# A change to a kernel

A Trainium2 kernel in Tile for eight cores. Each change is traced through the code before it is run; then its result is given, and at the end why.

## The inputs

From the reference program:

~~~python
D_MODEL = 2048
BATCH = 1
SEQ = 256
DEPTH = 2
N_A_LAYERS = DEPTH // 2
N_B_LAYERS = DEPTH - N_A_LAYERS
EPS = 1e-6
GLA_HEADS = 4
GLA_DK = D_MODEL // 2
GLA_DV = D_MODEL
GLA_HK = GLA_DK // GLA_HEADS
GLA_HV = GLA_DV // GLA_HEADS
GLA_GATE_RANK = 16
GLA_GATE_TAU = 16.0
GLA_CHUNK = 64
GLA_IN = 2 * GLA_DK + 2 * GLA_DV + GLA_GATE_RANK
DIFF_HEAD_DIM = 128
DIFF_HEADS = D_MODEL // (2 * DIFF_HEAD_DIM)
DIFF_VDIM = 2 * DIFF_HEAD_DIM
DIFF_QK = DIFF_HEADS * 2 * DIFF_HEAD_DIM
DIFF_V = DIFF_HEADS * DIFF_VDIM
Q_BLOCK = 128
D_FF = -(-8 * D_MODEL // (3 * 256)) * 256
kernel_name = "yoco_gla_diffattn_hybrid"
_drawn_inputs = setup_float32
def setup_float32(seed: int = 0) -> dict:
    key = jax.random.key(0)
    ks = jax.random.split(key, 24)
    f32 = jnp.float32
    def w(k, shape, fan_in):
        return jax.random.normal(k, shape, f32) * (fan_in ** -0.5)
    def gain(k, shape):
        return 1.0 + 0.02 * jax.random.normal(k, shape, f32)
    return {
        "x": jax.random.normal(ks[0], (BATCH, SEQ, D_MODEL), f32),
        "gla_attn_norm": gain(ks[1], (N_A_LAYERS, D_MODEL)),
        "gla_w_in": w(ks[2], (N_A_LAYERS, D_MODEL, GLA_IN), D_MODEL),
        "gla_w_alpha2": w(ks[3], (N_A_LAYERS, GLA_GATE_RANK, GLA_DK), GLA_GATE_RANK),
        "gla_b_alpha": 0.1 * jax.random.normal(ks[4], (N_A_LAYERS, GLA_DK), f32),
        "gla_head_norm": gain(ks[5], (N_A_LAYERS, GLA_HV)),
        "gla_w_out": w(ks[6], (N_A_LAYERS, GLA_DV, D_MODEL), GLA_DV),
        "kv_norm": gain(ks[7], (D_MODEL,)),
        "w_kv": w(ks[8], (D_MODEL, DIFF_QK + DIFF_V), D_MODEL),
        "k_norm": gain(ks[9], (DIFF_HEAD_DIM,)),
        "diff_attn_norm": gain(ks[10], (N_B_LAYERS, D_MODEL)),
        "diff_w_q": w(ks[11], (N_B_LAYERS, D_MODEL, DIFF_QK), D_MODEL),
        "diff_q_norm": gain(ks[12], (N_B_LAYERS, DIFF_HEAD_DIM)),
        "diff_lambda_q1": 0.1 * jax.random.normal(ks[13], (N_B_LAYERS, DIFF_HEAD_DIM), f32),
        "diff_lambda_k1": 0.1 * jax.random.normal(ks[14], (N_B_LAYERS, DIFF_HEAD_DIM), f32),
        "diff_lambda_q2": 0.1 * jax.random.normal(ks[15], (N_B_LAYERS, DIFF_HEAD_DIM), f32),
        "diff_lambda_k2": 0.1 * jax.random.normal(ks[16], (N_B_LAYERS, DIFF_HEAD_DIM), f32),
        "diff_head_norm": gain(ks[17], (N_B_LAYERS, DIFF_VDIM)),
        "diff_w_out": w(ks[18], (N_B_LAYERS, DIFF_V, D_MODEL), DIFF_V),
        "ffn_norm": gain(ks[19], (DEPTH, D_MODEL)),
        "ffn_w_in": w(ks[20], (DEPTH, D_MODEL, 2 * D_FF), D_MODEL),
        "ffn_w_out": w(ks[21], (DEPTH, D_FF, D_MODEL), D_FF),
    }
def setup_float32(seed=0):
    import zlib
    import numpy as np
    out = dict(_drawn_inputs(seed))
    spreads = {}
    factors = {'gla_head_norm': 3.921,
     'kv_norm': 4.338,
     'k_norm': 5.731,
     'diff_attn_norm': 6.477,
     'diff_q_norm': 6.87,
     'diff_lambda_q1': 64.0,
     'diff_lambda_k1': 30.572,
     'diff_head_norm': 29.309,
     'ffn_norm': 2.838}
    for name, (base, spread) in spreads.items():
        noise = np.random.default_rng([zlib.crc32(name.encode()), seed]).standard_normal(out[name].shape)
        drawn = base * np.exp(spread * noise) if base else spread * noise
        out[name] = __import__('jax').numpy.asarray(drawn.astype(out[name].dtype))
    for name, factor in factors.items():
        out[name] = (out[name] * factor).astype(out[name].dtype)
    return out
def setup_inputs():
    return {k: jnp.asarray(v).astype(jnp.bfloat16) for k, v in setup_float32(0).items()}
~~~

## The kernel

This version passes the check below. Parts that the changes do not touch are left out, as marked.

~~~python
import math
import ml_dtypes
import numpy as np
import concourse.bass as bass
from concourse import mybir
BF = mybir.dt.bfloat16
F32 = mybir.dt.float32
F16 = mybir.dt.float16
ACT = mybir.ActivationFunctionType
ALU = mybir.AluOpType
PSUM = bass.MemoryType.PSUM
GROUP = [list(range(8))]
C8 = ("core_a", "core_b", "hbm")
EPS = 1e-6
LAMBDA_INIT = 0.8 - 0.6 * math.exp(-0.3)
FH = 704
HS = 2.0 ** -6
PLAN = [27, 35, 35, 35, 42, 42, 47, 48, 49, 49, 49, 52, 52, 54, 54, 54, 54, 54, 55, 67, 67, 67, 67, 67, 72, 72, 72, 72, 72, 72]
LNX = "natural_log_exp_and_others"
def input_shard_spec():
    return {
        "gla_w_alpha2": (None, None, ("core_a", "core_b")),
        "gla_b_alpha": (None, ("core_a", "core_b")),
        "gla_head_norm": (None, "hbm"),
        "gla_w_out": (None, None, C8),
        "kv_norm": (C8,),
        "diff_attn_norm": (None, C8),
        "diff_w_q": (None, None, C8),
        "diff_w_out": (None, None, C8),
        "ffn_norm": (None, C8),
    }
def kernel(tc, ins, outs):
    nc = tc.nc
    out = outs[0]
    pid = nc.sync.partition_id()
    V, S, T, G = nc.vector, nc.scalar, nc.tensor, nc.gpsimd
    bf = ml_dtypes.bfloat16
# ... lines 38 to 46 left out
    scan_m = np.tile((tt % 64 != 0).astype(np.float32)[None, :], (128, 1))
    slope = np.zeros((8, 128, 1), np.float32)
    slope[:, :, 0] = (2.0 ** (-8.0 * np.arange(1, 9) / 8.0))[:, None]
    tab_a = nc.inline_tensor(np.concatenate([np.eye(128, dtype=np.float32), cm, scan_m], axis=1).astype(bf), name="tab_a")
    tab_b = nc.inline_tensor(np.concatenate([nd.reshape(128, 384), mk.reshape(128, 384)], axis=1).astype(bf), name="tab_b")
    slope_t = nc.inline_tensor(slope, name="tab_slope")
    with (
        tc.tile_pool(name="const", bufs=1) as cp,
        tc.tile_pool(name="wts", bufs=14) as wp,
        tc.tile_pool(name="act", bufs=2) as ap,
        tc.tile_pool(name="recv", bufs=1) as rp,
        tc.tile_pool(name="mm", bufs=5, space=PSUM) as pmm,
        tc.tile_pool(name="sm", bufs=3, space=PSUM) as psm,
    ):
        S.preload_act_table_set(LNX)
        rx = [rp.tile([128, 8, 3, 128], F16, name=f"rx{t}") for t in range(2)]
        ry = [rp.tile([128, 8, 3, 128], F32, name=f"ry{t}") for t in range(2)]
        rh = [[rp.tile([128, 8, 4 - 2 * p, 128], F16, name=f"rh{t}{p}") for p in range(2)] for t in range(2)]
        r2 = [b[:].rearrange("p r j n -> p (r j n)")[:, 0:2560].bitcast(F16).rearrange("p (r j n) -> p r j n", r=8, j=5) for b in ry]
        ryb = [b[:].rearrange("p r j n -> p (r j n)")[:, 0:1024].bitcast(BF).rearrange("p (r j n) -> p r j n", r=8, j=2) for b in ry]
        bufs = rx + ry + rh[0] + rh[1]
        xf = [wp.tile([128, 2048], BF, tag="w", name="xf") for _ in range(2)]
        tabs = cp.tile([128, 3, 128], BF, name="tabs")
        for t in range(2):
            for h in range(2):
                nc.sync.dma_start(
                    out=xf[t][:, h * 1024:(h + 1) * 1024], in_=ins["x"][0, t * 128:(t + 1) * 128, h * 1024:(h + 1) * 1024]
                )
            if t == 0:
                nc.sync.dma_start(out=tabs[:].rearrange("p a b -> p (a b)"), in_=tab_a[:, :])
        ident = tabs[:, 0, :]
        VEC1 = [("gla_attn_norm", 16), ("gla_head_norm", 2)]
        VEC2 = [("ffn_norm", 4), ("kv_norm", 2), ("diff_attn_norm", 2), ("diff_head_norm", 2), ("k_norm", 1), ("diff_q_norm", 1),
                ("diff_lambda_q1", 1), ("diff_lambda_k1", 1), ("diff_lambda_q2", 1), ("diff_lambda_k2", 1)]
        col, ncol = {}, 0
        for n, w in VEC1 + VEC2:
            col[n] = ncol
            ncol += w
        vec = cp.tile([128, ncol], F32, name="vec")
        rows = [cp.tile([32, 128], BF, name=f"vrows{g}") for g in range(2)]
        def load_row(g, r, n, w, eng):
            if n == "ffn_norm":
                src = ins[n].rearrange("l (j p) -> (l j) p", p=128)
            else:
                src = (ins[n][:] if n in ("kv_norm", "k_norm") else ins[n][0]).rearrange("(j p) -> j p", p=128)
            return eng.dma_start(out=rows[g][r:r + w, :], in_=src)
        for n, w in VEC1:
            load_row(0, col[n], n, w, nc.scalar)
        wa2 = cp.tile([17, 256], BF, name="wa2")
        nc.scalar.dma_start(out=wa2[0:16, :], in_=ins["gla_w_alpha2"][0])
        nc.scalar.dma_start(out=wa2[16:17, :], in_=ins["gla_b_alpha"][0:1, :])
        def vc(n, j=0):
            return vec[:, col[n] + j:col[n] + j + 1]
        ROWS = [(0, 128), (128, 128), (256, 128), (384, 128), (512, 128), (640, 64)]
        queue, wt = [], {}
        def cols(src, c0, n, k0):
            a = src[k0 * 128:(k0 + 8) * 128, c0:c0 + n] if isinstance(c0, int) else src[k0 * 128:(k0 + 8) * 128, bass.ds(c0, n)]
            return a.rearrange("(k p) c -> p k c", p=128)
        def q_mat(key, src, c0):
            def load(h):
                w = wp.tile([128, 8, 256], BF, tag="w", name="w")
                wt[key].append(w)
                return nc.sync.dma_start(out=w[:], in_=cols(src, c0, 256, 8 * h))
            wt[key] = []
            for h in range(2):
                queue.append((key, 1.59, lambda h=h: load(h)))
        def q_any(key, cost, fn):
            queue.append((key, cost, fn))
        gin = ins["gla_w_in"][0]
        wa = cp.tile([128, 16, 16], BF, name="wa")
        xin = cp.tile([128, 2, 256], BF, name="xin")
        slp = cp.tile([128, 1], F32, name="slp")
        tbb = cp.tile([128, 2, 384], BF, name="tbb")
        hd = (pid // 2) * 256
        q_mat("k", gin, hd + 1024)
        q_any("wa", 0.9, lambda: nc.sync.dma_start(
            out=wa[:], in_=gin[:, 6144:6160].rearrange("(k p) c -> p k c", p=128), allow_slow_non_contiguous=True))
        q_mat("q", gin, hd)
        q_mat("v", gin, pid * 256 + 2048)
        q_mat("r", gin, pid * 256 + 4096)
        q_any("xin", 0.4, lambda: nc.sync.dma_start(
            out=xin[:], in_=ins["x"][0][:, bass.ds(pid * 256, 256)].rearrange("(t p) d -> p t d", p=128)))
        nrow2 = 0
        for n, w in VEC2:
            q_any("rows", 0.1, lambda n=n, w=w, r=nrow2: load_row(1, r, n, w, nc.sync))
            nrow2 += w
        q_any("slp", 0.1, lambda: nc.sync.dma_start(out=slp[:], in_=slope_t[bass.ds(pid, 1)].rearrange("o p f -> (o p) f")))
        q_mat("o", ins["gla_w_out"][0], 0)
        q_any("tbb", 0.6, lambda: nc.sync.dma_start(out=tbb[:].rearrange("p a b -> p (a b)"), in_=tab_b[:, :]))
        def q_ffn(l):
            src = ins["ffn_w_in"][l]
            for ch in range(2):
                q_mat(f"g{l}{ch}", src, pid * FH + 256 * ch)
                q_mat(f"u{l}{ch}", src, pid * FH + 5632 + 256 * ch)
            wt[f"l{l}"] = []
            for h in range(2):
                def alloc(h=h):
                    w = wp.tile([128, 8, 384], BF, tag="w6", name="w6", bufs=2)
                    wt[f"l{l}"].append(w)
                    return part(pid * FH + 512, 192, 0, h)
                def part(c0, n, off, h):
                    return nc.sync.dma_start(out=wt[f"l{l}"][h][:, :, off:off + n], in_=cols(src, c0, n, 8 * h))
                q_any(f"l{l}", 1.2, alloc)
                q_any(f"l{l}", 0.73, lambda h=h: part(pid * FH + 5632 + 640, 64, 192, h))
                q_any(f"l{l}", 0.8, lambda h=h: part(pid * FH + 5632 + 512, 128, 256, h))
            if l == 0:
                wo = ins["ffn_w_out"][0]
            else:
                wo = ins["ffn_w_out"][1][:, bass.ds(pid * 256, 256)].rearrange("(r f) c -> f r c", f=FH)
            for i, (r0, n) in enumerate(ROWS):
                def load(i=i, r0=r0, n=n):
                    w = wp.tile([128, 8, 256], BF, tag="w", name="w")
                    wt[f"o{l}{i}"] = w
                    if l == 0:
                        return nc.sync.dma_start(out=w[0:n].rearrange("p k c -> p (k c)"), in_=wo[bass.ds(pid * FH + r0, n), :])
                    return nc.sync.dma_start(out=w[0:n], in_=wo[r0:r0 + n])
                q_any(f"o{l}{i}", 1.59 if n == 128 else 0.8, load)
        wkv = ins["w_kv"]
        q_ffn(0)
        q_mat("dk", wkv, pid * 256)
        q_mat("dq", ins["diff_w_q"][0], 0)
        q_mat("dv", wkv, pid * 256 + 2048)
        q_mat("do", ins["diff_w_out"][0], 0)
        q_ffn(1)
        plan = iter(PLAN)
        gate, emitted, sends = [], [], []
        def emit_w():
            key, cost, fn = queue.pop(0)
            d = fn()
            for g in gate:
                tc.add_manual_dep(
                    d.ins, g, mybir.DependencyInfo(mybir.DependencyClass.Sync, mybir.DependencyReason.DATA), reason="exchange first"
                )
            gate.clear()
            emitted.append((key, cost, d.ins.name))
        def W(key):
            while any(k == key for k, _, _ in queue):
                emit_w()
            return wt.get(key)
        def MM(out_, lhs, rhs, **kw):
            T.matmul(out_, lhs, rhs, **kw)
        tabset = [LNX]
        def lnx():
            if tabset[0] != LNX:
                S.preload_act_table_set(LNX)
                tabset[0] = LNX
        def TR(out_, in_, idn):
            T.transpose(out_, in_, idn)
        def const(val, dt, name, w):
            t_ = cp.tile([128, w], dt, name=name)
            G.memset(t_[:], val)
            return t_
        eps = const(EPS, F32, "eps", 1)
        one = const(1.0, F32, "one", 1)
# ... lines 201 to 205 left out
        hs_t = [cp.tile([128, 6, 128], F16, name=f"hs{t}") for t in range(2)]
        at_t = [cp.tile([128, 128], F16, name=f"at{t}") for t in range(2)]
        al_t = [cp.tile([17, 128], F16, name=f"al{t}") for t in range(2)]
        for t in range(2):
            G.memset(al_t[t][:], 1.0)
            G.memset(at_t[t][:], 0.0)
            G.memset(hs_t[t][64:128, 5, :], 0.0)
        ident_f = cp.tile([128, 128], F32, name="ident_f")
        ident16 = cp.tile([128, 128], F16, name="ident16")
        V.tensor_copy(ident16[:], ident)
        V.tensor_copy(ident_f[:], ident)
        cmask = cp.tile([128, 128], mybir.dt.uint16, name="cmask")
        smask = cp.tile([128, 2, 128], F32, name="smask")
        bias = cp.tile([128, 3, 128], F32, name="bias")
        lprod = cp.tile([128, 2], F32, name="lprod")
        lam = cp.tile([128, 4], F32, name="lam")
        qg = cp.tile([128, 1], F32, name="qg")
        og = cp.tile([128, 2], F32, name="og")
        def mm_tile(name="mm"):
            return pmm.tile([128, 512], F32, tag="mm", name=name)
        def sm_tile(dt=F32, name="sm"):
            return psm.tile([128, 512 if dt == F32 else 1024], dt, tag="sm", name=name)
        def t1(shape=(128, 2, 128), dt=F32, name="t1"):
            return ap.tile(list(shape), dt, tag="t1", name=name, bufs=10)
        def th(shape=(128, 128), dt=F32, name="th"):
            return ap.tile(list(shape), dt, tag="th", name=name, bufs=12)
        def fl(a):
            return a[:].rearrange("p j n -> p (j n)")
        def rstd_of(ps, out_, n, epsc=None):
            l = ap.tile([128, 512], F32, tag="t2", name="lnt", bufs=3)
            if epsc is None:
                S.activation(l[:, 0:n], ps, ACT.Ln, bias=eps[:])
            else:
                V.tensor_tensor(l[:, 0:n], ps, epsc, ALU.add)
                S.activation(l[:, 0:n], l[:, 0:n], ACT.Ln)
            S.activation(out_, l[:, 0:n], ACT.Exp, scale=-0.5)
        def bc(a, n):
            return a.unsqueeze(1).broadcast_to([a.shape[0], n, a.shape[1]])
        def pj(a):
            return a.rearrange("p (j n) -> p j n", j=2)
        def sigmoid(dst, src, n, hi=128):
            e = t1((128, 256), name="sg_e")
            S.activation(e[0:hi, 0:n], src, ACT.Exp, scale=-1.0)
            V.tensor_scalar(e[0:hi, 0:n], e[0:hi, 0:n], 1.0e18, 1.0, ALU.min, ALU.add)
            S.activation(e[0:hi, 0:n], e[0:hi, 0:n], ACT.Ln)
            S.activation(dst, e[0:hi, 0:n], ACT.Exp, scale=-1.0)
        with (
            tc.collective(replica_groups=GROUP, shared_outs=[b[:] for b in bufs], sems=30) as cc,
            tc.manual_schedule(
                engines={mybir.EngineType.PE, mybir.EngineType.DVE, mybir.EngineType.Activation, mybir.EngineType.SP}
            ),
        ):
            sems = iter(cc.sems)
            def bcast(dst, src, made, cost, pat="R p j n -> S p R j n", how="repeat"):
                before = next(plan)
                while queue and len(emitted) < before:
                    emit_w()
                sem = next(sems)
                inc = cc.remote_dma_broadcast_einops(dst, src, remote_sem=sem, **{how: pat})
                cc.wait_inc(sem, inc, acquire=[dst])
                gate.clear()
                gate.append(made.ins.name)
                sends.append((made.ins.name, cost))
            xr, cur_c, cur_ic = [None, None], [None, None], [None, None]
            rs_st = [{}, {}]
            def res_half(t, j, ps, scale, gains, dst, dt):
                d = rs_st[t]
                if j == 0:
                    d["old"] = xr[t]
                    xr[t] = ap.tile([128, 2, 128], F32, tag="xr", name="xr", bufs=4)
                    n = 2 * len(gains) + 1
                    d["snd"] = ap.tile([128, n, 128], dt, tag=f"snd{n}", name=f"snd{n}", bufs=3 if n == 3 else 2)
                    d["sq"] = t1(name="sq")
                snd, x1 = d["snd"], xr[t]
                V.scalar_tensor_tensor(out=x1[:, j, :], in0=ps[:, 0:128], scalar=scale, in1=d["old"][:, j, :], op0=ALU.mult, op1=ALU.add)
                S.activation(d["sq"][:, j, :], x1[:, j, :], ACT.Square)
                def scaled(g, slot):
                    gn, o = gains[g]
                    if dt == F16:
                        return V.scalar_tensor_tensor(
                            out=snd[:, slot, :], in0=x1[:, j, :], scalar=vc(gn, o + j), in1=cur_c[t], op0=ALU.mult, op1=ALU.mult
                        )
                    return V.tensor_scalar(snd[:, slot, :], x1[:, j, :], vc(gn, o + j), None, ALU.mult)
                def cast_d(a):
                    return a if dt == F16 else a.bitcast(BF)
                made = scaled(0, j)
                if j == 0:
                    bcast(cast_d(dst[:, :, 0:1, :]), snd[:, 0:1, :], made, 0.73)
                else:
                    made = V.tensor_tensor(snd[:, 2, :].bitcast(BF), d["sq"][:, 0, :], d["sq"][:, 1, :], ALU.add)
                    bcast(cast_d(dst[:, :, 1:3, :]), snd[:, 1:3, :], made, 1.46)
# ... lines 297 to 300 left out
            def stats_pre(buf):
                b = buf[:, :, 2, :].bitcast(BF)
                a4 = t1((128, 4, 128), BF, name="a4")
                V.tensor_tensor(a4[:], b[:, 0:4, :], b[:, 4:8, :], ALU.add)
                a2 = th((128, 2, 128), BF, name="a2")
                V.tensor_tensor(a2[:], a4[:, 0:2, :], a4[:, 2:4, :], ALU.add)
                return a2
            def stats(t, a2, damped, carry):
                ps = sm_tile()
                for i in range(2):
                    MM(ps[:, 0:128], ones_d[:], a2[:, i, :], start=i == 0, stop=i == 1)
                l = th(name="lnt")
                r1 = ap.tile([128, 128], F32, tag="rsd", name="rsd", bufs=4)
                lnx()
# ... lines 315 to 317 left out
                if damped:
                    rs = ap.tile([128, 128], F32, tag="rsd", name="rsd", bufs=4)
                    V.tensor_tensor(rs[:], r1[:], cur_ic[t], ALU.mult)
                nxt = None
                if carry:
                    cc_ = ap.tile([128, 2, 128], F32, tag="cc", name="cc", bufs=4)
                    S.activation(cc_[:, 1, :], l[:], ACT.Exp, scale=0.5)
                    def nxt():
                        V.tensor_scalar(cc_[:, 0, :], r1[:], 1.0, None, ALU.min)
                        V.tensor_scalar(cc_[:, 1, :], cc_[:, 1, :], 1.0, None, ALU.max)
                        cur_c[t], cur_ic[t] = cc_[:, 0, :], cc_[:, 1, :]
                return rs, nxt
            def proj_j(ps, c0, w, rhs, j, ks=range(16)):
                ks = list(ks)
                for k in ks:
                    MM(ps[:, c0:c0 + 128], w[k // 8][:, k % 8, j * 128:(j + 1) * 128], rhs(k), start=k == ks[0], stop=k == ks[-1])
            def proj_tok(ps, w, lhs):
                for k in range(16):
                    MM(ps[:, 0:256], lhs(k), w[k // 8][:, k % 8, :], start=k == 0, stop=k == 15)
            EVEN_ODD = [2 * r for r in range(8)] + [2 * r + 1 for r in range(8)]
            xt, r0s = [None, None], [None, None]
            def s0_norm(t):
                ssq = ap.tile([128, 6], F32, tag="ssq", name="ssq")
                scr = ap.tile([128, 1024], BF, tag="scr", name="scr", bufs=1)
                S.activation(scr[:], xf[t][:, 0:1024], ACT.Square, accum_out=ssq[:, 0:1])
                scr2 = ap.tile([128, 512], BF, tag="scr2", name="scr2", bufs=1)
                V.scalar_tensor_tensor(
                    out=scr2[:], in0=xf[t][:, 1024:1536], scalar=1.0, in1=xf[t][:, 1024:1536], op0=ALU.mult, op1=ALU.mult, accum_out=ssq[:, 1:2]
                )
                S.activation(scr[:, 0:512], xf[t][:, 1536:2048], ACT.Square, accum_out=ssq[:, 2:3])
                V.scalar_tensor_tensor(out=ssq[:, 3:4], in0=ssq[:, 0:1], scalar=ssq[:, 1:2], in1=ssq[:, 2:3], op0=ALU.add, op1=ALU.add)
                S.activation(ssq[:, 4:5], ssq[:, 3:4], ACT.Ln, scale=1.0 / 2048, bias=eps[:])
                r0s[t] = ap.tile([128, 2], F32, tag="r0", name="r0")
                S.activation(r0s[t][:, 0:1], ssq[:, 4:5], ACT.Exp, scale=-0.5)
                xs = rh[t][1][:].rearrange("p r j n -> p (r j n)")
                for h in range(2):
                    V.tensor_scalar(xs[:, h * 1024:(h + 1) * 1024], xf[t][:, h * 1024:(h + 1) * 1024], r0s[t][:, 0:1], None, ALU.mult)
                S.activation(r0s[t][:, 1:2], ssq[:, 4:5], ACT.Exp, scale=0.5)
            def s0_vec():
                ps = sm_tile(BF)
                TR(ps[:, 0:18], rows[0][0:18, :], ident[0:18, 0:18])
                V.tensor_copy(vec[:, 0:18], ps[:, 0:18])
            def s0_tr(t, q):
                xs = rh[t][1][:].rearrange("p r j n -> p (r j n)")
                xt[t] = rh[t][0][:].rearrange("p r j n -> p (r j n)")[:, 0:2048].rearrange("p (k n) -> p k n", k=16)
                ps = sm_tile(F16) if q % 2 else pmm.tile([128, 1024], F16, tag="mm", name="mmt")
                for k in range(4):
                    TR(ps[:, k * 128:(k + 1) * 128], xs[:, (4 * q + k) * 128:(4 * q + k + 1) * 128], ident16[:])
                def evac():
                    g0 = col["gla_attn_norm"] + 4 * q
                    nd_ = (4, 0, 4, 2)[q]
                    if nd_:
                        gcol = vec[:, g0:g0 + nd_].unsqueeze(2).broadcast_to([128, nd_, 128])
                        V.tensor_tensor(xt[t][:, 4 * q:4 * q + nd_, :], ps[:, 0:nd_ * 128].rearrange("p (k n) -> p k n", k=nd_), gcol, ALU.mult)
                    for k in range(nd_, 4):
                        S.activation(xt[t][:, 4 * q + k, :], ps[:, k * 128:(k + 1) * 128], ACT.Copy, scale=vc("gla_attn_norm", 4 * q + k))
                return evac
            def s0_rest1(t):
                dg = t1(name="dg")
                for i in range(2):
                    V.tensor_scalar(dg[:, i, :], ident_f[:], r0s[t][:, i:i + 1], None, ALU.mult)
                return dg
            def s0_rest2(t, dg):
                ps = sm_tile()
                MM(ps[:, 0:256], ones_f[:], fl(dg), start=True, stop=True)
                W("xin")
                ps2 = sm_tile(BF)
                for j in range(2):
                    TR(ps2[:, j * 128:(j + 1) * 128], xin[:, t, j * 128:(j + 1) * 128], ident)
                cc_ = ap.tile([128, 2, 128], F32, tag="cc", name="cc", bufs=4)
                V.tensor_scalar(cc_[:, 0, :], ps[:, 0:128], 1.0, None, ALU.min)
                V.tensor_scalar(cc_[:, 1, :], ps[:, 128:256], 1.0, None, ALU.max)
                cur_c[t], cur_ic[t] = cc_[:, 0, :], cc_[:, 1, :]
                xr[t] = ap.tile([128, 2, 128], F32, tag="xr", name="xr", bufs=4)
                V.tensor_copy(fl(xr[t]), ps2[:, 0:256])
            def consts1():
                W("rows"), W("slp")
                ps = sm_tile(BF)
                TR(ps[:, 0:nrow2], rows[1][0:nrow2, :], ident[0:nrow2, 0:nrow2])
                V.tensor_copy(vec[:, 18:18 + nrow2], ps[:, 0:nrow2])
                for i in range(2):
                    V.tensor_tensor(lprod[:, i:i + 1], vc(f"diff_lambda_q{i+1}"), vc(f"diff_lambda_k{i+1}"), ALU.mult)
                V.tensor_scalar(qg[:], vc("diff_q_norm"), 128.0 ** -0.5, None, ALU.mult)
                V.tensor_scalar(og[:], vec[:, col["diff_head_norm"]:col["diff_head_norm"] + 2], 1.0 - LAMBDA_INIT, None, ALU.mult)
            def consts2():
                psl = sm_tile()
                MM(psl[:, 0:2], ones_f[:], lprod[:], start=True, stop=True)
                S.activation(lam[:, 0:2], psl[:, 0:2], ACT.Exp)
                V.tensor_tensor(lam[:, 2:3], lam[:, 1:2], lam[:, 0:1], ALU.subtract)
                V.tensor_scalar(lam[:, 3:4], lam[:, 2:3], -LAMBDA_INIT, None, ALU.add)
            def consts3():
                W("tbb")
                V.tensor_scalar(fl(bias), tbb[:, 1, :], -3.0e38, None, ALU.mult)
                V.scalar_tensor_tensor(out=fl(bias), in0=tbb[:, 0, :], scalar=slp[:], in1=fl(bias), op0=ALU.mult, op1=ALU.add)
            gl = [{}, {}]
            def g_a(t):
                W("wa")
                psa = sm_tile()
                for k in range(16):
                    MM(psa[0:16, 0:128], wa[:, k, :], xt[t][:, k, :], start=k == 0, stop=k == 15)
                V.tensor_copy(al_t[t][0:16, :], psa[0:16, 0:128])
            def g_k(t):
                d = gl[t]
                d["psk"] = mm_tile()
                for j in range(2):
                    proj_j(d["psk"], j * 128, W("k"), lambda k: xt[t][:, k, :], j)
            def g_z(t):
                d = gl[t]
                psz = sm_tile()
                for j in range(2):
                    MM(psz[:, j * 128:(j + 1) * 128], wa2[:, j * 128:(j + 1) * 128], al_t[t][:], start=True, stop=True)
                zm, za = t1(name="zm"), t1(name="za")
                S.activation(fl(za), psz[:, 0:256], ACT.Abs)
                V.tensor_scalar(fl(zm), psz[:, 0:256], 0.0, None, ALU.min)
                S.activation(za[:], za[:], ACT.Exp, scale=-1.0)
                S.activation(za[:], za[:], ACT.Ln, bias=one[:])
                yield
                V.tensor_tensor(zm[:], zm[:], za[:], ALU.subtract)
                cum = t1(name="cum")
                V.tensor_tensor_scan(fl(cum), fl(smask), fl(zm), 0.0, ALU.mult, ALU.add)
                yield
                d["eb"] = ap.tile([128, 2, 128], F32, tag="eb", name="eb")
                en = t1(name="en")
                S.activation(en[:], cum[:], ACT.Exp, scale=-1.0 / 16)
                S.activation(d["eb"][:], cum[:], ACT.Exp, scale=1.0 / 16)
                d["ki"] = ap.tile([128, 2, 128], F32, tag="ki", name="ki")
                V.tensor_tensor(d["ki"][:], pj(d["psk"][:, 0:256]), en[:], ALU.mult)
                yield
                d["ke"] = ap.tile([128, 2, 128], F16, tag="ke", name="ke")
                V.tensor_tensor(
                    d["ke"][:].rearrange("p j (c n) -> p j c n", c=2), d["ki"][:].rearrange("p j (c n) -> p j c n", c=2),
                    d["eb"][:, :, 63:128:64].unsqueeze(3).broadcast_to([128, 2, 2, 64]), ALU.mult,
                )
            def g_q(t):
                d = gl[t]
                ps = mm_tile()
                for j in range(2):
                    proj_j(ps, j * 128, W("q"), lambda k: xt[t][:, k, :], j)
                d["qd"] = ap.tile([128, 2, 128], F32, tag="qd", name="qd")
                V.scalar_tensor_tensor(out=fl(d["qd"]), in0=ps[:, 0:256], scalar=256.0 ** -0.5, in1=fl(d["eb"]), op0=ALU.mult, op1=ALU.mult)
            def g_v(t):
                d = gl[t]
                ps = mm_tile()
                proj_tok(ps, W("v"), lambda k: xt[t][:, k, :])
                d["vt"] = ap.tile([128, 256], F16, tag="vt", name="vt")
                S.activation(d["vt"][:], ps[:, 0:256], ACT.Copy)
            def g_attn(t):
                d = gl[t]
                ps = sm_tile()
                for j in range(2):
                    MM(ps[:, 0:128], d["ki"][:, j, :], d["qd"][:, j, :], start=j == 0, stop=j == 1)
                V.copy_predicated(at_t[t][:], cmask[:], ps[:, 0:128])
            def g_tr(t):
                d = gl[t]
                ps = sm_tile(F16)
                for j in range(2):
                    TR(ps[:, j * 128:(j + 1) * 128], d["ke"][:, j, :], ident16[:])
                d["kt"] = ap.tile([128, 256], F16, tag="kt", name="kt")
                S.activation(d["kt"][:], ps[:, 0:256], ACT.Copy)
            def g_st(t, c):
                d = gl[t]
                state = d["states"][-1] if c else (gl[0]["states"][-1] if t else None)
                if c == 0:
                    d["states"] = [state]
                pu = sm_tile()
                r = slice(c * 64, c * 64 + 64)
                for j in range(2):
                    MM(pu[:, j * 256:(j + 1) * 256], d["kt"][r, j * 128:(j + 1) * 128], d["vt"][r, :], start=True, stop=True)
                ns = ap.tile([128, 2, 256], F32, tag="st", name="st", bufs=3)
                if state is None:
                    V.tensor_copy(ns[:, 0, :], pu[:, 0:256])
                    S.activation(ns[:, 1, :], pu[:, 256:512], ACT.Copy)
                else:
                    for j in range(2):
                        V.scalar_tensor_tensor(
                            out=ns[:, j, :], in0=state[:, j, :], scalar=d["eb"][:, j, c * 64 + 63:c * 64 + 64],
                            in1=pu[:, j * 256:(j + 1) * 256], op0=ALU.mult, op1=ALU.add,
                        )
                d["states"].append(ns)
            def g_r(t):
                d = gl[t]
                ps = mm_tile()
                for j in range(2):
                    proj_j(ps, j * 128, W("r"), lambda k: xt[t][:, k, :], j)
                d["psr"] = ps
            def g_r2(t):
                d = gl[t]
                ps = d["psr"]
                d["rr"] = ap.tile([128, 2, 128], F32, tag="rr", name="rr")
                sg = t1((128, 256), name="sgr")
                sigmoid(sg[:], ps[:, 0:256], 256)
                for j in range(2):
                    sl = slice(j * 128, (j + 1) * 128)
                    V.scalar_tensor_tensor(out=d["rr"][:, j, :], in0=ps[:, sl], scalar=vc("gla_head_norm", j), in1=sg[:, sl], op0=ALU.mult, op1=ALU.mult)
            YW = 320
            ryf = [b[:].rearrange("p r j n -> p r (j n)") for b in ry]
            def g_o(t):
                d = gl[t]
                po = sm_tile()
                for vi in range(2):
                    MM(po[:, vi * 128:(vi + 1) * 128], d["vt"][:, vi * 128:(vi + 1) * 128], at_t[t][:], start=True, stop=False)
                    mms = [(c, j) for c in range(2) if d["states"][c] is not None for j in range(2)]
                    for c, j in mms:
                        MM(
                            po[:, vi * 128 + c * 64:vi * 128 + c * 64 + 64], d["states"][c][:, j, vi * 128:(vi + 1) * 128],
                            d["qd"][:, j, c * 64:c * 64 + 64], start=False, stop=(c, j) == mms[-1],
                        )
                snd = ap.tile([128, YW], F32, tag="sndy", name="sndy")
                sq = t1((128, 256), name="sq")
                S.activation(sq[:], po[:, 0:256], ACT.Square)
                V.tensor_tensor(pj(snd[:, 0:256]), pj(po[:, 0:256]), d["rr"][:], ALU.mult)
                made = V.tensor_tensor(snd[:, 256:320].bitcast(BF), sq[:, 0:128], sq[:, 128:256], ALU.add)
                bcast(ryf[t][:, :, 0:YW], snd[:], made, 3.64, "R p f -> S p R f")
            def s3_pre(t):
                sv = ryf[t][:, :, 256:320].bitcast(BF)
                ps = sm_tile()
                for c in range(2):
                    MM(ps[:, 0:512].rearrange("p (h n) -> p h n", h=4), ones_v[:], sv[:, c:8:2, :], start=c == 0, stop=c == 1)
                rhd = ap.tile([128, 4, 128], F32, tag="t2", name="rhd", bufs=3)
                lnx()
                rstd_of(ps[:, 0:512], rhd[:].rearrange("p h n -> p (h n)"), 512)
                for h in (3, 0, 1, 2):
                    (G if h == 3 else V).tensor_tensor(
                        rh[t][0][:, 2 * h:2 * h + 2, 0:2, :], ryf[t][:, 2 * h:2 * h + 2, 0:256].rearrange("p r (j n) -> p r j n", j=2),
                        rhd[:, h:h + 1, :].unsqueeze(1).broadcast_to([128, 2, 2, 128]), ALU.mult,
                    )
            def s3(t, j):
                ps = mm_tile()
                proj_j(ps, 0, W("o"), lambda k: rh[t][0][:, k // 2, k % 2, :], j)
                res_half(t, j, ps, 1.0, [("ffn_norm", 0)], rx[t], F16)
            def cast(a, dt):
                return a if dt == F16 else a.bitcast(BF)
# ... lines 550 to 585 left out
            def f_in(t, l, i):
                f_mm(t, l, i)
                f_act(t, l, i)
            def f_in0(t, l):
                a2 = stats_pre(rx[t])
                f_mm(t, l, 0)
                rsf[t], nxt = stats(t, a2, l == 0, l == 0)
                f_act(t, l, 0)
                nxt_c[t] = nxt
# ... lines 595 to 614 left out
            def f_sum(t, j):
                ps = mm_tile()
                for r in range(8):
                    MM(ps[:, 0:128], ident16[:], rh[t][0][:, r, j, :], start=r == 0, stop=r == 7)
                if j == 0:
                    nxt_c[t]()
                res_half(t, j, ps, 1.0 / HS, [("kv_norm", 0), ("diff_attn_norm", 0)], r2[t], F16)
            def f_out(t, part):
                if part == 0:
                    pso[t] = [mm_tile(), mm_tile()]
                tiles = [(part, j) for j in range(2)] if part < 4 else [(i, part - 4) for i in (4, 5)]
                for i, j in tiles:
                    w2, n = W(f"o1{i}"), ROWS[i][1]
                    for r in range(8):
                        h = rh[t][i // 4][0:n, r, i % 4, :].bitcast(BF)
                        MM(pso[t][j][:, 0:128], h, w2[0:n, r, j * 128:(j + 1) * 128], start=(i, r) == (0, 0), stop=(i, r) == (5, 7))
            fin = [None, None]
            def f_done1(t, j):
                if j == 0:
                    fin[t] = th((128, 2, 128), BF, name="sndf")
                snd = fin[t]
                made = V.tensor_tensor(snd[:, j, :], pso[t][j][:, 0:128], xtok[t][:, j * 128:(j + 1) * 128], ALU.add)
                bcast(ryb[t][:, :, j:j + 1, :], snd[:, j:j + 1, :], made, 0.73)
                nc.sync.dma_start(
                    out=out[0, t * 128:(t + 1) * 128, :].rearrange("p (r j n) -> p r j n", r=8, j=2)[:, :, j, :], in_=ryb[t][:, :, j, :]
                )
            da = [{}, {}]
            rsv = ap.tile([128, 256], F32, tag="rsv", name="rsv", bufs=1)
# ... lines 643 to 659 left out
            def d_norm(t, name, gain):
                raw, sq = da[t][name]
                p2 = sm_tile()
                MM(p2[:, 0:256], ones_h[:], sq[:], start=True, stop=True)
                rq = t1((128, 256), name="rq")
                rstd_of(p2[:, 0:256], rq[:], 256)
                o = ap.tile([128, 2, 128], F16, tag=f"d{name}", name=f"d{name}")
                V.scalar_tensor_tensor(out=fl(o), in0=fl(raw), scalar=gain, in1=rq[:], op0=ALU.mult, op1=ALU.mult)
                da[t][name + "T"] = o
            def d_v(t):
                ps = mm_tile()
                proj_tok(ps, W("dv"), lambda k: r2[t][:, k // 2, k % 2, :])
                da[t]["v"] = ap.tile([128, 256], F16, tag="dv", name="dv")
                S.activation(da[t]["v"][:], ps[:, 0:256], ACT.Copy)
            def d_score(t):
                nk = t + 1
                psc = sm_tile()
                for c in range(2):
                    for kb in range(nk):
                        o0 = (c * nk + kb) * 128
                        MM(psc[:, o0:o0 + 128], da[t]["qT"][:, c, :], da[kb]["kT"][:, c, :], start=True, stop=True)
                N = nk * 128
                sc = ap.tile([128, 2, 256], F32, tag="t2", name="sc", bufs=3)
                bsl = bias[:, t * t:t * t + nk, :].rearrange("p a b -> p (a b)")
                mx = ap.tile([128, 2], F32, tag="mx", name="mx")
                pe = t1((128, 2, 256), BF, name="pe")
                sm = ap.tile([128, 4], F32, tag="smx", name="smx")
                for c in range(2):
                    V.tensor_tensor(sc[:, c, 0:N], psc[:, c * N:(c + 1) * N], bsl, ALU.add)
                    V.tensor_reduce(mx[:, c:c + 1], sc[:, c, 0:N], mybir.AxisListType.X, ALU.max, negate=True)
                    S.activation(pe[:, c, 0:N], sc[:, c, 0:N], ACT.Exp, bias=mx[:, c:c + 1], accum_out=sm[:, c:c + 1])
                V.reciprocal(sm[:, 2:4], sm[:, 0:2])
                V.tensor_tensor(sm[:, 3:4], sm[:, 3:4], lam[:, 3:4], ALU.mult)
                pa = th((128, 256), BF, name="pa")
                V.tensor_scalar(pa[:, 0:N], pe[:, 0, 0:N], sm[:, 2:3], None, ALU.mult)
                V.scalar_tensor_tensor(out=pa[:, 0:N], in0=pe[:, 1, 0:N], scalar=sm[:, 3:4], in1=pa[:, 0:N], op0=ALU.mult, op1=ALU.add)
                V.tensor_tensor(pa[:, 0:N], pa[:, 0:N], rsv[:, 0:N], ALU.mult)
                da[t]["pa"] = pa
            def d_at(t):
                N = (t + 1) * 128
                pst = sm_tile(BF)
                for kb in range(t + 1):
                    TR(pst[:, kb * 128:(kb + 1) * 128], da[t]["pa"][:, kb * 128:(kb + 1) * 128], ident)
                aT = th((128, 256), BF, name="aT")
                V.tensor_copy(aT[:, 0:N], pst[:, 0:N])
                da[t]["aT"] = aT
            def d_o(t):
                nk = t + 1
                po = sm_tile()
                for vi in range(2):
                    for kb in range(nk):
                        MM(
                            po[:, vi * 128:(vi + 1) * 128], da[kb]["v"][:, vi * 128:(vi + 1) * 128],
                            da[t]["aT"][:, kb * 128:(kb + 1) * 128], start=kb == 0, stop=kb == nk - 1,
                        )
                sq = th((128, 2, 128), BF, name="sqo")
                S.activation(fl(sq), po[:, 0:256], ACT.Square)
                da[t]["po"] = (po, sq)
            def d_on(t):
                po, sq = da[t]["po"]
                p2 = sm_tile()
                for j in range(2):
                    MM(p2[:, 0:128], ones_o[:], sq[:, j, :], start=j == 0, stop=j == 1)
                ro = th(name="ro")
                lnx()
                rstd_of(p2[:, 0:128], ro[:], 128)
                snd = th((128, 2, 128), BF, name="sndo")
                for j in range(2):
                    made = V.scalar_tensor_tensor(
                        out=snd[:, j, :], in0=po[:, j * 128:(j + 1) * 128], scalar=og[:, j:j + 1], in1=ro[:], op0=ALU.mult, op1=ALU.mult
                    )
                bcast(rh[t][0][:, :, 0:2, :].bitcast(BF), snd[:], made, 1.46)
            xtok = [None, None]
            def s8(t, j):
                ps = mm_tile()
                proj_j(ps, 0, W("do"), lambda k: rh[t][0][:, k // 2, k % 2, :].bitcast(BF), j)
                res_half(t, j, ps, 1.0, [("ffn_norm", 2)], rx[t], BF)
            def s8_tok(t):
                pst = sm_tile()
                for j in range(2):
                    T.transpose(pst[:, j * 128:(j + 1) * 128], xr[t][:, j, :], ident_f[:])
                xtok[t] = ap.tile([128, 256], F32, tag="xtok", name="xtok")
                V.tensor_copy(xtok[t][:], pst[:, 0:256])
            A, B = 0, 1
            V.tensor_copy(ident16[:], ident)
            V.tensor_copy(ident_f[:], ident)
            s0_norm(A)
            s0_vec()
            for q in range(4):
                s0_tr(A, q)()
            V.tensor_copy(cmask[:], tabs[:, 1, :])
            for j in range(2):
                V.tensor_copy(smask[:, j, :], tabs[:, 2, :])
            s0_norm(B)
            g_k(A); g_a(A)
            z = g_z(A)
            next(z)
            ev = [s0_tr(B, q) for q in range(4)]
            ev[0](); next(z); ev[1](); ev[2](); next(z); ev[3]()
            for _ in z: pass
            dgA = s0_rest1(A)
            g_q(A); g_v(A)
            g_attn(A); g_tr(A); g_r(A); g_st(A, 0); g_a(B); g_st(A, 1); g_r2(A); g_o(A)
            dgB = s0_rest1(B)
            g_k(B)
            for _ in g_z(B): pass
            g_r(B); g_q(B)
            s3_pre(A)
            g_r2(B)
            s0_rest2(A, dgA)
            g_v(B); consts1(); s0_rest2(B, dgB)
            g_attn(B); g_tr(B)
            s3(A, 0); g_st(B, 0); s3(A, 1); g_o(B); consts2()
            f_in0(A, 0)
            f_in(A, 0, 1); f_in(A, 0, 2)
            s3_pre(B)
            f_in(A, 0, 3)
            s3(B, 0); s3(B, 1)
# ... lines 778 to 782 left out
            consts3()
            d_proj(A, "k", 0, True)
            d_proj(A, "q", 3)
            f_rs(B, 0); d_norm(A, "k", vc("k_norm")); d_norm(A, "q", qg[:])
# ... lines 787 to 790 left out
            s8(A, 0); s8(A, 1)
            d_proj(B, "k", 0, True)
            s8_tok(A)
            d_proj(B, "q", 3); d_norm(B, "k", vc("k_norm"))
# ... lines 795 to 810 left out
~~~

## The check

Each version is built for the chip and then run in the instruction-level simulator with its race detector on. The run must end, and the outputs must be finite and agree with the reference within bounds. A version can fail by a data race, a semaphore race, a deadlock, NaN or inf, wrong values, a read of memory that it has not written, or a refusal by the build. The simulator fills memory that was never written with NaN and refuses most reads of bytes that still belong to an earlier tile. Tile gives a tile its slot at its first write; tiles of one tag take their slots in the order in which the code first writes them, while other ready work may be reordered; a deadlock over slots is found when the kernel is built.

## Change 1, to the kernel above

~~~diff
--- before.py
+++ after.py
@@ -15,7 +15,7 @@
 LAMBDA_INIT = 0.8 - 0.6 * math.exp(-0.3)
 FH = 704
 HS = 2.0 ** -6
-PLAN = [27, 35, 35, 35, 42, 42, 47, 48, 49, 49, 49, 52, 52, 54, 54, 54, 54, 54, 55, 67, 67, 67, 67, 67, 72, 72, 72, 72, 72, 72]
+PLAN = [24, 32, 32, 32, 39, 39, 44, 45, 46, 46, 46, 49, 49, 51, 51, 51, 51, 51, 52, 64, 64, 64, 64, 64, 69, 69, 69, 69, 69, 69]
 LNX = "natural_log_exp_and_others"
 def input_shard_spec():
     return {
@@ -67,13 +67,13 @@
         bufs = rx + ry + rh[0] + rh[1]
         xf = [wp.tile([128, 2048], BF, tag="w", name="xf") for _ in range(2)]
         tabs = cp.tile([128, 3, 128], BF, name="tabs")
-        for t in range(2):
-            for h in range(2):
-                nc.sync.dma_start(
-                    out=xf[t][:, h * 1024:(h + 1) * 1024], in_=ins["x"][0, t * 128:(t + 1) * 128, h * 1024:(h + 1) * 1024]
-                )
-            if t == 0:
-                nc.sync.dma_start(out=tabs[:].rearrange("p a b -> p (a b)"), in_=tab_a[:, :])
+        def load_x(t, h):
+            return nc.sync.dma_start(
+                out=xf[t][:, h * 1024:(h + 1) * 1024], in_=ins["x"][0, t * 128:(t + 1) * 128, h * 1024:(h + 1) * 1024]
+            )
+        load_x(0, 0), load_x(0, 1)
+        nc.sync.dma_start(out=tabs[:].rearrange("p a b -> p (a b)"), in_=tab_a[:, :])
+        load_x(1, 0)
         ident = tabs[:, 0, :]
         VEC1 = [("gla_attn_norm", 16), ("gla_head_norm", 2)]
         VEC2 = [("ffn_norm", 4), ("kv_norm", 2), ("diff_attn_norm", 2), ("diff_head_norm", 2), ("k_norm", 1), ("diff_q_norm", 1),
@@ -91,10 +91,14 @@
                 src = (ins[n][:] if n in ("kv_norm", "k_norm") else ins[n][0]).rearrange("(j p) -> j p", p=128)
             return eng.dma_start(out=rows[g][r:r + w, :], in_=src)
         for n, w in VEC1:
-            load_row(0, col[n], n, w, nc.scalar)
+            load_row(0, col[n], n, w, nc.gpsimd)
         wa2 = cp.tile([17, 256], BF, name="wa2")
-        nc.scalar.dma_start(out=wa2[0:16, :], in_=ins["gla_w_alpha2"][0])
-        nc.scalar.dma_start(out=wa2[16:17, :], in_=ins["gla_b_alpha"][0:1, :])
+        nc.gpsimd.dma_start(out=wa2[0:16, :], in_=ins["gla_w_alpha2"][0])
+        nc.gpsimd.dma_start(out=wa2[16:17, :], in_=ins["gla_b_alpha"][0:1, :])
+        nrow2 = 0
+        for n, w in VEC2:
+            load_row(1, nrow2, n, w, nc.gpsimd)
+            nrow2 += w
         def vc(n, j=0):
             return vec[:, col[n] + j:col[n] + j + 1]
         ROWS = [(0, 128), (128, 128), (256, 128), (384, 128), (512, 128), (640, 64)]
@@ -119,20 +123,16 @@
         tbb = cp.tile([128, 2, 384], BF, name="tbb")
         hd = (pid // 2) * 256
         q_mat("k", gin, hd + 1024)
+        q_any("x1", 0.8, lambda: load_x(1, 1))
+        q_mat("r", gin, pid * 256 + 4096)
         q_any("wa", 0.9, lambda: nc.sync.dma_start(
             out=wa[:], in_=gin[:, 6144:6160].rearrange("(k p) c -> p k c", p=128), allow_slow_non_contiguous=True))
         q_mat("q", gin, hd)
         q_mat("v", gin, pid * 256 + 2048)
-        q_mat("r", gin, pid * 256 + 4096)
         q_any("xin", 0.4, lambda: nc.sync.dma_start(
             out=xin[:], in_=ins["x"][0][:, bass.ds(pid * 256, 256)].rearrange("(t p) d -> p t d", p=128)))
-        nrow2 = 0
-        for n, w in VEC2:
-            q_any("rows", 0.1, lambda n=n, w=w, r=nrow2: load_row(1, r, n, w, nc.sync))
-            nrow2 += w
         q_any("slp", 0.1, lambda: nc.sync.dma_start(out=slp[:], in_=slope_t[bass.ds(pid, 1)].rearrange("o p f -> (o p) f")))
         q_mat("o", ins["gla_w_out"][0], 0)
-        q_any("tbb", 0.6, lambda: nc.sync.dma_start(out=tbb[:].rearrange("p a b -> p (a b)"), in_=tab_b[:, :]))
         def q_ffn(l):
             src = ins["ffn_w_in"][l]
             for ch in range(2):
@@ -163,6 +163,7 @@
                 q_any(f"o{l}{i}", 1.59 if n == 128 else 0.8, load)
         wkv = ins["w_kv"]
         q_ffn(0)
+        q_any("tbb", 0.6, lambda: nc.sync.dma_start(out=tbb[:].rearrange("p a b -> p (a b)"), in_=tab_b[:, :]))
         q_mat("dk", wkv, pid * 256)
         q_mat("dq", ins["diff_w_q"][0], 0)
         q_mat("dv", wkv, pid * 256 + 2048)
@@ -212,8 +213,6 @@
             G.memset(hs_t[t][64:128, 5, :], 0.0)
         ident_f = cp.tile([128, 128], F32, name="ident_f")
         ident16 = cp.tile([128, 128], F16, name="ident16")
-        V.tensor_copy(ident16[:], ident)
-        V.tensor_copy(ident_f[:], ident)
         cmask = cp.tile([128, 128], mybir.dt.uint16, name="cmask")
         smask = cp.tile([128, 2, 128], F32, name="smask")
         bias = cp.tile([128, 3, 128], F32, name="bias")
@@ -335,12 +334,12 @@
                 for k in range(16):
                     MM(ps[:, 0:256], lhs(k), w[k // 8][:, k % 8, :], start=k == 0, stop=k == 15)
             EVEN_ODD = [2 * r for r in range(8)] + [2 * r + 1 for r in range(8)]
-            xt, r0s = [None, None], [None, None]
+            xt, r0s, dgh = [None, None], [None, None], [None, None]
             def s0_norm(t):
                 ssq = ap.tile([128, 6], F32, tag="ssq", name="ssq")
                 scr = ap.tile([128, 1024], BF, tag="scr", name="scr", bufs=1)
+                scr2 = ap.tile([128, 512], BF, tag="scr2", name="scr2", bufs=1)
                 S.activation(scr[:], xf[t][:, 0:1024], ACT.Square, accum_out=ssq[:, 0:1])
-                scr2 = ap.tile([128, 512], BF, tag="scr2", name="scr2", bufs=1)
                 V.scalar_tensor_tensor(
                     out=scr2[:], in0=xf[t][:, 1024:1536], scalar=1.0, in1=xf[t][:, 1024:1536], op0=ALU.mult, op1=ALU.mult, accum_out=ssq[:, 1:2]
                 )
@@ -349,20 +348,19 @@
                 S.activation(ssq[:, 4:5], ssq[:, 3:4], ACT.Ln, scale=1.0 / 2048, bias=eps[:])
                 r0s[t] = ap.tile([128, 2], F32, tag="r0", name="r0")
                 S.activation(r0s[t][:, 0:1], ssq[:, 4:5], ACT.Exp, scale=-0.5)
-                xs = rh[t][1][:].rearrange("p r j n -> p (r j n)")
-                for h in range(2):
-                    V.tensor_scalar(xs[:, h * 1024:(h + 1) * 1024], xf[t][:, h * 1024:(h + 1) * 1024], r0s[t][:, 0:1], None, ALU.mult)
+                dgh[t] = th((128, 128), F16, name="dgh")
+                V.tensor_scalar(dgh[t][:], ident, r0s[t][:, 0:1], 32.0, ALU.mult, ALU.mult)
                 S.activation(r0s[t][:, 1:2], ssq[:, 4:5], ACT.Exp, scale=0.5)
             def s0_vec():
                 ps = sm_tile(BF)
                 TR(ps[:, 0:18], rows[0][0:18, :], ident[0:18, 0:18])
-                V.tensor_copy(vec[:, 0:18], ps[:, 0:18])
+                V.tensor_scalar(vec[:, 0:16], ps[:, 0:16], 1.0 / 32, None, ALU.mult)
+                V.tensor_copy(vec[:, 16:18], ps[:, 16:18])
             def s0_tr(t, q):
-                xs = rh[t][1][:].rearrange("p r j n -> p (r j n)")
                 xt[t] = rh[t][0][:].rearrange("p r j n -> p (r j n)")[:, 0:2048].rearrange("p (k n) -> p k n", k=16)
-                ps = sm_tile(F16) if q % 2 else pmm.tile([128, 1024], F16, tag="mm", name="mmt")
+                ps = sm_tile() if q % 2 else mm_tile("mmt")
                 for k in range(4):
-                    TR(ps[:, k * 128:(k + 1) * 128], xs[:, (4 * q + k) * 128:(4 * q + k + 1) * 128], ident16[:])
+                    MM(ps[:, k * 128:(k + 1) * 128], xf[t][:, (4 * q + k) * 128:(4 * q + k + 1) * 128], dgh[t][:], start=True, stop=True)
                 def evac():
                     g0 = col["gla_attn_norm"] + 4 * q
                     nd_ = (4, 0, 4, 2)[q]
@@ -391,7 +389,7 @@
                 xr[t] = ap.tile([128, 2, 128], F32, tag="xr", name="xr", bufs=4)
                 V.tensor_copy(fl(xr[t]), ps2[:, 0:256])
             def consts1():
-                W("rows"), W("slp")
+                W("slp")
                 ps = sm_tile(BF)
                 TR(ps[:, 0:nrow2], rows[1][0:nrow2, :], ident[0:nrow2, 0:nrow2])
                 V.tensor_copy(vec[:, 18:18 + nrow2], ps[:, 0:nrow2])
@@ -741,34 +739,39 @@
                 xtok[t] = ap.tile([128, 256], F32, tag="xtok", name="xtok")
                 V.tensor_copy(xtok[t][:], pst[:, 0:256])
             A, B = 0, 1
-            V.tensor_copy(ident16[:], ident)
-            V.tensor_copy(ident_f[:], ident)
             s0_norm(A)
             s0_vec()
             for q in range(4):
                 s0_tr(A, q)()
+            g_k(A)
+            V.tensor_copy(ident16[:], ident)
+            V.tensor_copy(ident_f[:], ident)
             V.tensor_copy(cmask[:], tabs[:, 1, :])
             for j in range(2):
                 V.tensor_copy(smask[:, j, :], tabs[:, 2, :])
+            W("x1")
             s0_norm(B)
-            g_k(A); g_a(A)
+            for q in range(4):
+                s0_tr(B, q)()
+            g_r(A)
+            g_r2(A)
+            g_a(A)
             z = g_z(A)
-            next(z)
-            ev = [s0_tr(B, q) for q in range(4)]
-            ev[0](); next(z); ev[1](); ev[2](); next(z); ev[3]()
+            g_k(B)
             for _ in z: pass
             dgA = s0_rest1(A)
-            g_q(A); g_v(A)
-            g_attn(A); g_tr(A); g_r(A); g_st(A, 0); g_a(B); g_st(A, 1); g_r2(A); g_o(A)
+            g_q(A); g_tr(A)
+            g_v(A); g_attn(A); g_st(A, 0); g_a(B); g_o(A); g_st(A, 1)
             dgB = s0_rest1(B)
-            g_k(B)
-            for _ in g_z(B): pass
-            g_r(B); g_q(B)
+            z = g_z(B)
+            next(z)
+            g_r(B); next(z)
+            s0_rest2(A, dgA); consts1()
+            for _ in z: pass
+            g_q(B); s0_rest2(B, dgB); g_r2(B)
             s3_pre(A)
-            g_r2(B)
-            s0_rest2(A, dgA)
-            g_v(B); consts1(); s0_rest2(B, dgB)
-            g_attn(B); g_tr(B)
+            g_v(B); g_tr(B)
+            g_attn(B)
             s3(A, 0); g_st(B, 0); s3(A, 1); g_o(B); consts2()
             f_in0(A, 0)
             f_in(A, 0, 1); f_in(A, 0, 2)
~~~

### Trace

1. Hunks in order.
 - `PLAN`: every entry drops by 3.
 - x loads: `load_x`; the quarter (1,1) is no longer issued up front.
 - Row, `wa2` and `VEC2` loads move to the Pool queue; `rows[1]` is filled early.
 - Queue: "x1" added, "r" moved before "wa", ten "rows" entries removed, "tbb" moved behind `q_ffn(0)`.
 - First copies of `ident16`/`ident_f` removed.
 - `s0_norm`: `xs` in `rh[t][1]` goes; `dgh` (tag "th", F16) comes.
 - `s0_vec`: columns 0:16 scaled by 1/32.
 - `s0_tr`: matmul with `dgh` into F32 PSUM (tags "sm", "mm").
 - `consts1`: no `W("rows")`.
 - Main sequence: new order.

2. Queue counts. Before: k2, wa1, q2, v2, r2, xin1, rows10, slp1, o2, tbb1 = 24, then ffn 20, dk/dq/dv/do 8, ffn 20 = 72, the last `PLAN` entry. After: k2, x1 1, r2, wa1, q2, v2, xin1, slp1, o2 = 14, ffn 20, tbb 1, 8, 20 = 63. The last entry, 69, exceeds 63, but `while queue and len(emitted) < before` stops on the empty queue. Prefetch therefore runs six to seven items further ahead than before, which puts pressure on tag "w" (14 slots).

3. Slots at the first bcast, `g_o(A)`, 24 items: 14 + ten ffn items (eight "w" tiles, two writes to a "w6" tile). "w" tiles: xf 2, k, r, q, v, o 10, ffn 8 = 20, so six releases are needed. In code order xf (2) and k (2, as `g_k(B)` now precedes) are already released. Tiles 19 and 20 need two more, which `g_r(B)` gives, later in the code. Is there a cycle? On PE before `g_r(B)` stand `g_o(A)`, `g_st(A, 1)` and the `g_z(B)` matmul. Their weights (wa2, r, q, v) are all earlier on SP, and none reads a received buffer. Of a bcast, the first load after it waits only for `made`, not for the send. SP waits and PE goes on, so this closes whatever queue carries the send.

4. `s3(A, 0)`, 32 items: 14 + 18, so 12 + 8 + 4 = 24 tiles, ten releases. xf, k, r, q, v are ten, all released earlier in the code. Closes exactly.

5. `s3(B, 0)`, 39 items, if the fifth bcast is this one, as the printed calls suggest: 35 + dk, dq. Tiles: 12 + 14 + 4 = 30, so 16 releases. Ten are done; o (2) follows after `s3(B, 1)`; g00 and u00 follow only after B's layer-0 input matmuls, which need the buffers that `s3(B, 0)` and `s3(B, 1)` send. In the old code 42 items gave 12 + 8 + 4 = 24 tiles and needed ten, so this dependence is new.

6. Does step 5 make a cycle? Stuck load (SP) → B's layer-0 matmul → receipt of the `s3(B, j)` sends. The cycle closes only if the send is issued on SP behind the stuck load. The code gates the following load on `made.ins` ("exchange first"). Such an edge would be superfluous if the send preceded the load on the same in-order queue, so it points to another queue. The engine of `remote_dma_broadcast_einops` is not printed. Weights for that matmul (g0, u0, l0) are items 15 to 28, ahead of dq, so PE needs nothing behind the stuck load. Open only on the send's queue.

7. Later entries. 44 items: 35 tiles, 21 releases, i.e. everything through ffn0's input pairs plus one o0 tile, released by B's `f_out`-like step (left out). Matmuls before it in the printed order need at most dk and dq, tiles 27 to 30, ahead of 35. With 64 the queue empties: 48 tiles, 34 releases, ending with do, released by `s8(B, 1)`, whose own weights are ahead. No weight cycle is visible.

8. `s0_tr` arithmetic. out = lhsT.T @ rhs: `xf` slice [token, feature], `dgh` = diag(32·rstd), giving [feature, token] = 32·x·rstd. Evacuation multiplies by `vec[:, 0:16]`, now gain/32, for both the DVE and the `ACT.Copy` path. Columns 16:18 stay unscaled for `gla_head_norm`. F16 holds 32·rstd near 32. Correct.

9. Operand rules. BF stationary with F16 moving is the pairing `proj_j` already runs (`w` and `xt`). Output is F32, four disjoint 128-column groups in one bank, each start and stop complete; a later `first_mm` clears bits, not data, as the Trainium skill's PSUM page states. `dgh` takes one pointer scalar and one immediate. Legal.

10. Who writes first? `ident` comes from the `tab_a` load, before `s0_norm`. `xf[1]`'s second half is written by `W("x1")`, emitted before `s0_norm(B)`. `ident_f` and `ident16` are copied before `s0_rest1(A)` and `g_tr(A)`; `cmask` before `g_attn`, `smask` before `g_z`. `rows[1][0:16]` is filled by Pool DMAs earlier in the code, and the transpose in `consts1` depends on that tile. `nrow2` = 4+2+2+2+1+1+4 = 16, matching the columns 18 onward. Closes.

11. Pool DMAs are BF to BF, plain copies, which SWDGE may issue.

12. Generators. `z = g_z(A)` runs in the `for` after `g_a(A)`; `g_k(A)` has set `psk`. `g_z(B)`: first `next` to Ln, second to the scan, the rest makes `eb`, `ki`, `ke` before `g_q(B)` and `g_tr(B)`. `gl[1]["psk"]` was set by the early `g_k(B)`.

13. `g_o(A)` before `g_st(A, 1)`: after `g_st(A, 0)` `states` = [None, s1]; the loop takes c = 1 only. Then `g_st(A, 1)` reads s1 and adds s2; `g_st(B, 0)` starts from s2 and adds s3. Tag "st" has 3 slots, three tiles. `rr` is ready from `g_r2(A)`. Good.

14. PSUM slots. "mm": psk A across two `s0_tr(B)` tiles, `g_r(A)` and psk B: at most four of five. Later psk B, psr B and q B: three. "sm": `s0_rest2` holds two, the others one at a time; psz is read before the first yield. No cycle.

15. `rh`. `xt[A]` in `rh[0][0]` is overwritten by `s3_pre(A)`, after `g_a`, `g_k`, `g_r`, `g_q`, `g_v` of A. `xt[B]` is last read by `g_v(B)`, before `s3_pre(B)`. Tile orders these. Dropping `xs` only removes accesses to `rh[t][1]`.

16. Weighing. Values, first writes, PSUM and operands close. The riskiest part is the deeper prefetch on tag "w": 30 tiles asked for at `s3(B, 0)` with ten releases behind. The `gate` line points to sends off the SP queue, and then the loads merely stall. If the sends share SP, the build finds a slot deadlock. The forecast is a pass, with deadlock the main alternative.

Verdict before the run: it passes the check (chance of passing: 70 in 100).

### Result

The version passed the check.

## Why change 1 passed

A near version was refused by the build:

~~~text
ValueError: Not enough space for pool "recv" with 60 kb per partition, max_allocated=0 in MemoryType.SB. There was 59.71875 kb per partition left
Pool allocated at kernel.py:67
~~~

From that version to this one:

~~~diff
--- before.py
+++ after.py
@@ -349,5 +349,5 @@
                 r0s[t] = ap.tile([128, 2], F32, tag="r0", name="r0")
                 S.activation(r0s[t][:, 0:1], ssq[:, 4:5], ACT.Exp, scale=-0.5)
-                dgh[t] = ap.tile([128, 128], F16, tag="dgh", name="dgh")
+                dgh[t] = th((128, 128), F16, name="dgh")
                 V.tensor_scalar(dgh[t][:], ident, r0s[t][:, 0:1], 32.0, ALU.mult, ALU.mult)
                 S.activation(r0s[t][:, 1:2], ssq[:, 4:5], ACT.Exp, scale=0.5)
~~~

The change could most easily have broken on SBUF space. `rp` needs two `rx` tiles of 6,144 bytes, two `ry` of 12,288, and two each of `rh` at 8,192 and 4,096: 61,440 bytes, the 60 KiB of the message.

The near version gave `dgh` a tag of its own, `ap.tile([128, 128], F16, tag="dgh", name="dgh")`. Pool `act` has `bufs=2`, so this costs 2 × 256 = 512 bytes per partition. The message leaves 59.71875 KiB, or 61,152 bytes, so `recv` was 288 bytes short.

`dgh[t] = th((128, 128), F16, name="dgh")` puts the same 256-byte tile under tag "th". Its 12 slots already hold 512-byte tiles, such as `th((128, 2, 128), BF, name="a2")`, so the pool does not grow. Giving back 512 bytes leaves 61,664, which is 224 more than needed. The later first writes of "th" tiles must still get their slots in order, and the pass shows that they do.

The deciding rule is the pool's: tiles of one tag share `bufs` slots of the largest size, and a new tag adds slots. The two builds bear it out and the message gives the limit. The Trainium skill gives about 208 KiB usable per partition, but the left-out lines prevent a full sum here.

On a chip. No chip run of this version is shown, and a pass in the simulator leaves that open.

The trace in hindsight. The forecast was right, resting on steps 2 to 15, with the prefetch of steps 5 to 7 left partly open. The risk that the near version exposes was not examined: step 1 notes "`dgh` (tag "th", F16) comes", and no step compares its 256 bytes with the 512-byte slots.

Step 3 is false in "Their weights (wa2, r, q, v) are all earlier on SP": `wa2` is loaded by `nc.gpsimd.dma_start`, and only r, q and v are on SP. The remaining counts recompute: 72, 63, 24 tiles, 30, 35 and 48.

Step 2 is too broad in "six to seven items further ahead": that holds up to the entry 52. The entries of 64 empty the queue where the old 67 left five items, so they run five ahead, and the last six entries empty it in both versions. In step 14, "the others one at a time" holds for the reordered part only: in the unchanged `d_on`, `po` and `p2` are both "sm" tiles and are held together.

Step 5 guessed that `s3(B, 0)` is the fifth send, step 6 guessed the queue of the sends, and step 7 rested on left-out lines. The pass settles that the deeper prefetch makes no slot deadlock in the build; which queue carries the sends stays unshown.

To carry over. When a change adds an SBUF tile to a kernel whose last pool barely fits, check whether its tag is new, which adds `bufs` times its size, or shared, where it costs nothing if it is no larger than the tag's largest tile. For a shared tag, also follow the order of first writes.
